# A change to a kernel

A Trainium2 kernel in raw Bass. Each change is traced through the code before it is run; then its result is given, and at the end why.

## The inputs

From the reference program:

~~~python
D_MODEL = 1024
BATCH = 1
SEQ = 1024
DEPTH = 2
DEC_BATCH = 1
DEC_SEQ = 64
PAST_LEN = 512
CHUNK = 64
WIDTH_A = 512
WIDTH_B = 512
MIX_WIDTH = WIDTH_A + WIDTH_B
SSM_GROUP_CH = 16
SSM_GROUPS = WIDTH_A // SSM_GROUP_CH
SSM_STATE = 64
POOL_WINDOWS = (2, 4, 8, 16)
POOL_GROUPS = len(POOL_WINDOWS)
POOL_GROUP_CH = WIDTH_B // POOL_GROUPS
POOL_HIST = max(POOL_WINDOWS) - 1
D_FF = 4 * D_MODEL
RMS_EPS = 1e-5
DT_MIN = 1e-3
DT_MAX = 1e-1
kernel_name = "s5_pool_hybrid_stream_step"
_drawn_inputs = setup_inputs
def setup_inputs(seed: int = 0) -> dict:
    key = jax.random.key(seed)
    ks = jax.random.split(key, 24)
    f32 = jnp.float32
    nrm = lambda k, s, sc: jax.random.normal(k, s, f32) * sc
    n_idx = jnp.arange(SSM_STATE, dtype=f32)
    lam_re = -0.5 + 0.01 * jax.random.normal(ks[5], (DEPTH, SSM_GROUPS, SSM_STATE), f32)
    lam_im = math.pi * n_idx[None, None, :] + 0.01 * jax.random.normal(ks[6], (DEPTH, SSM_GROUPS, SSM_STATE), f32)
    log_dt = jax.random.uniform(ks[7], (DEPTH, SSM_GROUPS), f32, math.log(DT_MIN), math.log(DT_MAX))
    return {
        "x_prompt": nrm(ks[0], (BATCH, SEQ, D_MODEL), 1.0),
        "x_sample": nrm(ks[1], (DEC_BATCH, DEC_SEQ, D_MODEL), 1.0),
        "state_ssm_re": nrm(ks[2], (DEPTH, DEC_BATCH, SSM_GROUPS, SSM_STATE), 0.1),
        "state_ssm_im": nrm(ks[3], (DEPTH, DEC_BATCH, SSM_GROUPS, SSM_STATE), 0.1),
        "state_pool": nrm(ks[4], (DEPTH, DEC_BATCH, POOL_HIST, WIDTH_B), 1.0),
        "g_mix": 1.0 + nrm(ks[8], (DEPTH, D_MODEL), 0.02),
        "g_ffn": 1.0 + nrm(ks[9], (DEPTH, D_MODEL), 0.02),
        "w_in": nrm(ks[10], (DEPTH, D_MODEL, MIX_WIDTH), D_MODEL ** -0.5),
        "ssm_lambda_re": lam_re,
        "ssm_lambda_im": lam_im,
        "ssm_log_dt": log_dt,
        "ssm_b_re": nrm(ks[11], (DEPTH, SSM_GROUPS, SSM_STATE, SSM_GROUP_CH), (2 * SSM_GROUP_CH) ** -0.5),
        "ssm_b_im": nrm(ks[12], (DEPTH, SSM_GROUPS, SSM_STATE, SSM_GROUP_CH), (2 * SSM_GROUP_CH) ** -0.5),
        "ssm_c_re": nrm(ks[13], (DEPTH, SSM_GROUPS, SSM_GROUP_CH, SSM_STATE), (2 * SSM_STATE) ** -0.5),
        "ssm_c_im": nrm(ks[14], (DEPTH, SSM_GROUPS, SSM_GROUP_CH, SSM_STATE), (2 * SSM_STATE) ** -0.5),
        "ssm_d": nrm(ks[15], (DEPTH, WIDTH_A), 1.0),
        "w_glu": nrm(ks[16], (DEPTH, WIDTH_A, WIDTH_A), WIDTH_A ** -0.5),
        "w_pool": nrm(ks[17], (DEPTH, POOL_GROUPS, POOL_GROUP_CH, POOL_GROUP_CH), POOL_GROUP_CH ** -0.5),
        "pool_scale": 1.0 + nrm(ks[18], (DEPTH, WIDTH_B), 0.05),
        "w_out": nrm(ks[19], (DEPTH, MIX_WIDTH, D_MODEL), MIX_WIDTH ** -0.5),
        "w_ff1": nrm(ks[20], (DEPTH, D_MODEL, D_FF), D_MODEL ** -0.5),
        "w_ff2": nrm(ks[21], (DEPTH, D_FF, D_MODEL), D_FF ** -0.5),
        "g_final": 1.0 + nrm(ks[22], (D_MODEL,), 0.02),
    }
def setup_inputs(seed=0):
    import zlib
    import numpy as np
    out = dict(_drawn_inputs(seed))
    spreads = {}
    factors = {'ssm_lambda_re': 3.14, 'ssm_c_re': 3.127, 'ssm_c_im': 3.169, 'g_final': 2.815}
    for name, (base, spread) in spreads.items():
        noise = np.random.default_rng([zlib.crc32(name.encode()), seed]).standard_normal(out[name].shape)
        drawn = base * np.exp(spread * noise) if base else spread * noise
        out[name] = __import__('jax').numpy.asarray(drawn.astype(out[name].dtype))
    for name, factor in factors.items():
        out[name] = (out[name] * factor).astype(out[name].dtype)
    return out
~~~

## The kernel

This version passes the check below. Parts that the changes do not touch are left out, as marked.

~~~python
from contextlib import ExitStack
import numpy as np
import concourse.bass as bass
from concourse import mybir
F32 = mybir.dt.float32
F32R = mybir.dt.float32r
ALU = mybir.AluOpType
ACT = mybir.ActivationFunctionType
P = 128
DM = 1024
LAYERS = 2
SEQ, DSEQ = 1024, 64
BLK = 8
JP, JS = SEQ // BLK, DSEQ // BLK
J = JP + JS
JW = J + 1
T = BLK * J
KD = DM // P
KA = 4
DFF = 4 * DM
GROUPS, CH, ST = 32, 16, 64
GP = GROUPS // 2
EPS = 1e-5
CHUNKS = ((0, 3), (3, 6), (6, 8))
WIDE = 3 * J
B_WIN, B_WOB, B_GLU, B_WOA, B_FF = 0, 8, 12, 14, 18
# ... lines 27 to 33 stand in the diff
C_M = 48
C_BRE = C_M + NM * GP
C_BIM, C_CRE, C_CIM = C_BRE + 256, C_BRE + 512, C_BRE + 768
C_ID = C_BRE + 1024
C_HIST = C_ID + 128
C_RC = C_HIST + 64
NPP = C_RC + 64
L_FFN, L_NEXT, L_SCALE, NLP = 0, 8, 16, 20
# ... lines 42 to 48 left out
def small_numbers():
    order = []
# ... lines 51 to 54 left out
    def kernels(l, q):
        order.extend(("kernel", l, q, gl) for gl in range(2))
    def drives(l, q):
        order.extend(("drive", l, 4 * q + g) for g in range(4))
    sums(0)
    for t in range(2, 8):
        if 3 <= t < 7:
            drives(0, t - 3)
        if t < 6:
# ... lines 64 to 69 stand in the diff
        kernels(1, q)
# ... lines 71 to 76 stand in the diff
def hybrid_trunk(nc, x_in, w_blocks, w_pool, prep_in, gain0, layer_in, dstate_in,
                 y_out, pool_out, ssm_out):
    x_hist = nc.dram_tensor("x_kept", (KD, P, T), F32, kind="Internal").ap()
# ... lines 80 to 85 left out
    SM = small_numbers()
    with ExitStack() as ctx:
        base = ((nc.sbuf_base + 31) // 32) * 32
        words = (nc.sbuf_usable_end - base) // 4
        def at(name, offset, shape, dt=F32):
            assert offset + int(np.prod(shape[1:])) <= words, name
            return nc.alloc_sbuf_tensor_at(name, list(shape), dt, offset=base + 4 * offset)
        def sem(name):
            return ctx.enter_context(nc.semaphore(name))
        x = at("x", 0, [P, KD, T])
        ub = at("ub", 0, [P, KA, BLK, J + 4])
        s0 = at("pool_s0", 4480, [P, BLK, J + 4])
# ... lines 98 to 103 stand in the diff
        decay = at("decay_rows", 7424, [P, 4, 2, JW])
        xq0 = at("x_quarter_0", 0, [P, 2, 4, BLK, CH])
# ... lines 106 to 113 stand in the diff
        ghi = at("hidden_high", G, [P, KA, T], F32R)
        glo = at("hidden_low", G + 4352, [P, KA, T], F32R)
        ublk = at("u_blocks", G, [P, GROUPS, J])
        w = at("states", G + 4352, [P, GP, 2, JW])
        ya = at("y_a", G + 4352, [P, KA, T])
        yah = at("y_a_high", G, [P, KA, T], F32R)
        yal = at("y_a_low", G + 4352, [P, KA, T], F32R)
# ... lines 121 to 166 left out
        R = E + 8704
        raw = at("w_raw", R, [P, 2, 1024])
        whi = at("w_high", R + 2048, [P, 2, 1024], F32R)
        wlo = at("w_low", R + 4096, [P, 2, 1024], F32R)
# ... lines 171 to 177 left out
        S = A + 3264
        ones = at("ones", S, [P, P])
        g0 = at("gain_0", S + 128, [P, KD])
        lp = at("layer_params", S + 136, [P, NLP])
# ... lines 182 to 185 left out
        ps = [ctx.enter_context(nc.psum_tensor(f"tile{i}", [P, 3, 512], F32)) for i in range(2)]
        sm = [ctx.enter_context(nc.psum_tensor(f"small{i}", [P, 512], F32)) for i in range(2)]
        raw_landed = [sem(f"raw_landed{i}") for i in range(2)]
        whi_made = sem("whi_made")
        wlo_made = sem("wlo_made")
        tile_done = sem("tile_done")
        tile_free = sem("tile_free")
        small_done = sem("small_done")
        small_free = sem("small_free")
        carry_done = sem("carry_done")
        carry_free = sem("carry_free")
        const_in = sem("const_in")
        x_in_s = [sem(f"x_in{i}") for i in range(KD)]
        sq_made = sem("sq_made")
# ... lines 200 to 210 left out
        lp_in = sem("lp_in")
        ph_in = sem("ph_in")
        wp_in = sem("wp_in")
# ... lines 214 to 228 left out
        ua_made = sem("ua_made")
        ua_out = sem("ua_out")
        ublk_in = [sem(f"ublk_in{i}") for i in range(4)]
# ... lines 232 to 238 stand in the diff
        scan_v = sem("scan_v")
        decay_made = sem("decay_made")
# ... lines 241 to 257 left out
        def f32(ap):
            return ap.bitcast(F32)
        def halves(tile, flat, also=()):
            yield (tile[:, 0:2, 0:WIDE], flat[:, 0:2 * WIDE].rearrange("p (c n) -> p c n", c=2),
                   *(a[:, 0:2 * WIDE].rearrange("p (c n) -> p c n", c=2) for a in also))
            yield (tile[:, 2, 0:2 * J], flat[:, 2 * WIDE:T], *(a[:, 2 * WIDE:T] for a in also))
        class Steps:
            def __init__(self, eng, semaphore):
                self.eng, self.sem, self.n = eng, semaphore, 0
            def __call__(self, ins):
                ins.then_inc(self.sem, 1)
# ... lines 269 to 272 left out
        def ff1_tile(l, cc, m):
            return l * NT + T_FF + 12 * cc + m
        def ff2_tile(l, cc, m):
            return l * NT + T_FF + 12 * cc + KA + m
        def ff_block(l, cc, n):
            return l * NB + B_FF + 8 * cc + n
        def w_parts(b):
            hi, lo = (whi_last, wlo_last) if b >= LAYERS * NB - 2 else (whi, wlo)
            return hi[:, b % 2, :], lo[:, b % 2, :]
        def last_tile(i):
# ... lines 283 to 288 stand in the diff
        def _(sp):
            def fetch(b):
                l, n = divmod(b, NB)
                if b > 1:
                    sp.wait_ge(wlo_made, b - 1)
                cc, n = divmod(n - B_FF, 8)
                if cc < 0 or n < KA:
                    src = w_blocks[b if cc < 0 else l * NB + B_FF + 16 * (cc // 2) + KA * (cc % 2) + n]
                    sp.dma_start(raw[:, b % 2, :], src).then_inc(raw_landed[b % 2], 16)
                else:
                    m = l * NB + B_FF + 16 * (cc // 2) + KD + 2 * (n - KA)
                    cols = slice(512 * (cc % 2), 512 * (cc % 2) + 512)
                    sp.dma_start(raw[:, b % 2, :].rearrange("p (a n) -> p a n", a=2),
                                 w_blocks[m:m + 2, :, cols].rearrange("a p n -> p a n")
                                 ).then_inc(raw_landed[b % 2], 16)
# ... lines 304 to 319 left out
            def load_more(l):
                sp.dma_start(prep_of[l].pp[:, C_BRE:], prep_in[l, :, C_BRE:C_HIST]).then_inc(bc_in, 16)
                sp.dma_start(dd[:, :], dstate_in[l]).then_inc(dd_in, 16)
            sp.dma_start(g0[:, :], gain0).then_inc(const_in, 16)
            sp.dma_start(prep_of[0].pp[:, 0:C_BRE], prep_in[0, :, 0:C_BRE]).then_inc(pp_in, 16)
# ... lines 325 to 327 left out
            for l in range(LAYERS):
                LB, LT = l * NB, l * NT
                for b in range(2, B_FF + 2):
                    if 4 <= b < 8:
                        store_u(l, b - 4)
                    fetch(LB + b)
                    if b == 3:
# ... lines 335 to 347 stand in the diff
                    if LB + b < LAYERS * NB:
                        fetch(LB + b)
                    if l == 0 and b == B_FF + 2:
                        sp.wait_ge(zlo_made, KA)
                        sp.wait_ge(st_v, 4)
                        load_prep(1)
                    if l == 0 and b == B_FF + 8 * 7 + 3:
                        sp.wait_ge(rot_out, 16)
                        sp.wait_ge(bt_out, 64)
                        sp.wait_ge(cy_out, 256)
                        sp.wait_ge(k_out, 256)
                        sp.dma_start(rot[:, :, :, :, :].rearrange("p h i g j -> p (h i g j)"), rot_dram).then_inc(rot_in, 16)
                        sp.dma_start(bt_all[:, :, :, :], bt_dram).then_inc(bt_in, 16)
# ... lines 361 to 367 left out
        def _(pe):
            def products(tile, slot, col, k, xh, xl, first, last):
                for n, (wt, xt) in enumerate(((whi, xh), (whi, xl), (wlo, xh))):
                    lhs = wt[:, slot, col * P:(col + 1) * P]
                    for c, (a, b) in enumerate(CHUNKS):
                        mm = pe.matmul(ps[tile][:, c, 0:(b - a) * J], lhs, xt[:, k, a * J:b * J],
                                       start=(first and n == 0), stop=(last and n == 2))
                return mm
            def product(tile, slot, col0, n_k, xh, xl, ready=None, backwards=False):
                order = list(range(n_k))[::-1] if backwards else list(range(n_k))
                for k in order:
                    if ready:
                        ready(k)
                    mm = products(tile, slot, col0 + k, k, xh, xl, k == order[0], k == order[-1])
                mm.then_inc(tile_done, 1)
            def tile_at(n):
                pe.wait_ge(tile_free, n + 1)
            def block_at(b):
                pe.wait_ge(wlo_made, b + 1)
            def small_at(n):
                pe.wait_ge(small_free, n + 1)
                return sm[n % 2]
# ... lines 390 to 398 left out
            def turns(l, q):
                d = prep_of[l]
                pe.wait_ge(x_quart, l * 4 + q + 1)
                for ri in range(2):
                    out = small_at(SM["turn", l, q, ri])
                    for g in range(4):
                        mm = pe.transpose(out[:, g * P:(g + 1) * P],
# ... lines 406 to 408 left out
            def kernels(l, q):
# ... lines 410 to 412 left out
                for g in range(4):
                    for ri, b in enumerate((d.bbr, d.bbi)):
                        for gl in range(2):
                            rows = slice(ST * gl, ST * gl + ST)
                            mm = pe.matmul(outs[gl][0:CH, g * P:(g + 1) * P], b[rows, 4 * q + g, :],
# ... lines 418 to 421 left out
            def drives(l, q):
                pe.wait_ge(ublk_in[q], 16 * BLK * (l + 1))
                if l == 0:
                    pe.wait_ge(small_free, SM["turn", 0, q, 1] + 1 + 2)
                elif q == 0:
                    pe.wait_ge(bt_in, 16)
                for g in range(4):
                    n = SM["drive", l, 4 * q + g]
                    out = small_at(n)
                    bt = stage0[:, g] if l == 0 else bt_all[:, 4 * q + g]
                    for ri in range(2):
                        for gl in range(2):
                            mm = pe.matmul(out[ST * gl:ST * gl + ST, ri * J:(ri + 1) * J],
                                           bt[:, ri, ST * gl:ST * gl + ST],
                                           ublk[:, 2 * (4 * q + g) + gl, :], start=True, stop=True)
                    mm.then_inc(small_done, 1)
# ... lines 438 to 443 stand in the diff
                    tile_at(1)
                    for k in range(KD):
# ... lines 446 to 449 left out
                        mm = products(0, 0, k, k, hhi, hlo, k == 0, k == KD - 1)
                        if k == KD - 1:
                            mm.then_inc(tile_done, 1)
# ... lines 453 to 457 left out
                    products(1, 1, KD - 1, KD - 1, hhi, hlo, False, True).then_inc(tile_done, 1)
                if l == 0:
                    first_tiles()
                for t in range(0 if l else 2, KD):
# ... lines 462 to 472 left out
                    if l == 0:
                        if 3 <= t < 7:
                            drives(0, t - 3)
# ... lines 476 to 508 stand in the diff
                    for u in range(4 * q, 4 * q + 4, 2):
                        for gl in range(2):
                            if u:
                                pe.wait_ge(carry_free, l * GP + u + gl - 1)
                            for i in range(2):
                                pe.matmul(sm[gl][:, i * J:(i + 1) * J], kin[:, 2 * (u + i) + gl, :],
                                          ublk[:, 2 * (u + i) + gl, :], start=(i == 0), stop=False)
                        for i in range(2):
                            for ri in range(2):
                                for gl in range(2):
                                    rows = slice(ST * gl, ST * gl + ST)
                                    mm = pe.matmul(sm[gl][:, i * J:(i + 1) * J], cy[rows, u + i, ri, :],
# ... lines 521 to 551 stand in the diff
                    for k in range(KA - 1):
                        if n == 0:
                            pe.wait_ge(zlo_made, l * KA + k + 1)
                        products(n, 0, KA * n + k, k, zhi, zlo, k == 0, False)
                pe.wait_ge(zlo_made, l * KA + KA)
                for n in range(2):
                    products(n, 0, KA * n + KA - 1, KA - 1, zhi, zlo, False, True).then_inc(tile_done, 1)
                for n in range(2, KA):
                    half_tile(B_GLU, T_GLU, n, zhi, zlo)
                for n in range(KD):
                    half_tile(B_WOA, T_WOA, n, yah, yal, None if n else lambda k: pe.wait_ge(ya_made, l * KA + k + 1))
                pe.wait_ge(carry_free, l * GP + GP)
# ... lines 564 to 605 left out
            def last_products(i, ks):
                _, m, cols, out = last_tile(i)
                wh, wl = w_parts(ff_block(1, NC - 1, KA + m // 2))
                for k in ks:
                    lhs = slice((KA * (m % 2) + k) * P, (KA * (m % 2) + k + 1) * P)
                    for n, (wt, xt) in enumerate(((wh, ghi), (wh, glo), (wl, ghi))):
                        mm = pe.matmul(out, wt[:, lhs], xt[:, k, cols],
# ... lines 613 to 627 left out
            for i in range(4, 3 * KD):
                if i >= 6:
                    pe.wait_ge(last_free, i - 5)
                if i < KD and i % 2 == 0:
                    block_at(ff_block(1, NC - 1, KA + i // 2))
# ... lines 633 to 635 left out
            last_sum(2)
        @block.scalar
# ... lines 638 to 643 stand in the diff
                if b < LAYERS * NB:
                    act.wait_ge(tile_done, last_tile + 1)
                    split_hi(b)
            def finish(m, phase, gain, keep):
# ... lines 648 to 650 left out
                act.activation(dst[:, :], x[:, m, :], ACT.Square).then_inc(sq_made, 1)
                if gain is not None:
                    act.activation(hhi[:, m, :], x[:, m, :], ACT.Copy, scale=gain[:, m:m + 1]).then_inc(hhi_made, 1)
                if keep is not None:
                    act.dma_start(keep, x[:, m, :]).then_inc(x_kept, 16)
            def roots(phase):
                for c, (a, b) in enumerate(CHUNKS):
                    n = SM["sum", phase, c]
                    act.wait_ge(small_done, n + 1)
                    act.activation(rms[:, a * J:b * J], sm[n % 2][:, 0:(b - a) * J], ACT.Sqrt,
                                   scale=1.0 / DM, bias=eps_col[:, :]).then_inc(small_free, 1)
            def turns(l, q):
# ... lines 663 to 670 left out
                for ri in range(2):
                    n = SM["turn", l, q, ri]
                    act.wait_ge(small_done, n + 1)
                    act.activation(d.bt[:, :, ri, :], sm[n % 2][:, :].rearrange("p (g n) -> p g n", n=P),
                                   ACT.Copy).then_inc(small_free, 1)
            def kernels(l, q):
# ... lines 677 to 681 left out
                for gl in range(2):
                    n = SM["kernel", l, q, gl]
                    act.wait_ge(small_done, n + 1)
                    act.activation(d.kst[:, gl, :, :], sm[n % 2][0:CH, :].rearrange("p (g n) -> p g n", n=P),
                                   ACT.Copy).then_inc(small_free, 1)
            def drives(l, q):
                for g in range(4 * q, 4 * q + 4):
                    n = SM["drive", l, g]
# ... lines 690 to 695 stand in the diff
                act.wait_ge(tables_made, l + 1)
                for a, b in ((1, JP), (JP + 1, JW)):
                    act.activation(decay[:, :, :, a:b],
                                   rmag[:, 4 * q:4 * q + 4].unsqueeze(2).unsqueeze(3).broadcast_to([P, 4, 2, b - a]),
                                   ACT.Copy).then_inc(decay_made, 1)
                if q == 0:
                    act.activation(decay[:, :, :, 0:JP + 1:JP],
                                   eps_col[:, :].unsqueeze(2).unsqueeze(3).broadcast_to([P, 4, 2, 2]),
                                   ACT.Copy, scale=0.0).then_inc(decay_made, 1)
# ... lines 705 to 719 left out
            for m in range(KD):
# ... lines 721 to 728 left out
                act.activation(((tr, ts)[m % 2] if m else rms)[:, :], x[:, m, :], ACT.Square).then_inc(sq_made, 1)
            act.wait_ge(ones_set, 1)
            def raw_tile(t):
                act.wait_ge(tile_done, t + 1)
                act.wait_ge(first_added, KD - 1)
                for pt_, out in halves(ps[t], (tr, ts)[t][:, :]):
                    ins = act.activation(out, pt_, ACT.Copy)
                ins.then_inc(tile_free, 1)
            for l in range(LAYERS):
                LB, LT = l * NB, l * NT
                for t in range(KD):
                    if l == 0 and t == 0:
# ... lines 741 to 747 stand in the diff
                        if 3 <= t < 7:
                            drives(0, t - 3)
                        if 2 <= t < 6:
# ... lines 751 to 756 stand in the diff
                        if t == 1:
                            act.wait_ge(x_kept, 16 * KD)
                            decays(1, 0)
                        if 2 <= t < 6:
# ... lines 761 to 776 stand in the diff
                    for u in range(4 * q, 4 * q + 4):
                        act.wait_ge(carry_done, l * GP + u + 1)
                        g = 2 * (u - u % 2) + u % 2
                        act.activation(ublk[:, g:g + 3:2, :], sm[u % 2][:, 0:2 * J].rearrange("p (n j) -> p n j", j=J),
                                       ACT.Copy).then_inc(carry_free, 1)
                    act.wait_ge(carry_free, l * GP + 4 * q + 4)
                    for tau in range(BLK):
                        act.dma_start(ya_dram[q * P:(q + 1) * P, tau, :].rearrange("(g c) j -> c g j", c=CH),
                                      ublk[CH * tau:CH * tau + CH, 8 * q:8 * q + 8, :]).then_inc(ya_out[q], 16)
# ... lines 786 to 788 left out
                def z(q):
                    act.wait_ge(gelu_made, l * KA + q + 1)
                    act.activation(zhi[:, q, :], ya[:, q, :], ACT.Copy).then_inc(z_made, 1)
                if l == 0:
# ... lines 793 to 796 left out
                    wob_ahead(1)
                    carried(1)
                    wob_ahead(2)
                    decays(0, 3)
                    gelus(0)
                    carried(2)
                    gelus(1)
                    carried(3)
                else:
                    decays(1, 3)
                    carried(0)
                    carried(1)
                    wob_ahead(0)
                    carried(2)
                    wob_ahead(1)
                    gelus(0)
                    carried(3)
                    gelus(1)
                    wob_ahead(2)
                act.wait_ge(st_v, l * 4 + 4)
                z(0)
                gelus(2)
                z(1)
                z(2)
                gelus(3)
                z(3)
                wob_ahead(3)
                for m in range(KA):
                    act.wait_ge(tile_done, LT + T_GLU + m + 1)
                    for pt_, out in halves(ps[m % 2], (tr, ts)[m % 2][:, :]):
                        ins = act.activation(out, pt_, ACT.Sigmoid)
                    ins.then_inc(sig_made, 1)
                    if m % 2:
                        ahead(LB + B_GLU + m // 2 + 2, LT + T_GLU + m)
                    act.wait_ge(tile_free, LT + T_GLU + m + 1 + 2)
                    act.activation(yah[:, m, :], ya[:, m, :], ACT.Copy).then_inc(yah_made, 1)
# ... lines 833 to 862 left out
            def last_roots(c):
# ... lines 864 to 866 left out
                act.activation(rms[:, a * J:b * J], sm[n % 2][:, 0:(b - a) * J], ACT.Sqrt,
                               scale=1.0 / DM, bias=eps_col[:, :]).then_inc(small_free, 1)
            for j in range(2):
                ahead(ff_block(1, NC - 1, KA + 2 + j), ff1_tile(1, NC - 1, KA - 1))
            for i in range(3 * KD):
                c, m, cols, _ = last_tile(i)
# ... lines 873 to 875 left out
                act.activation(((tr, ts)[m % 2] if m else rms)[:, cols], x[:, m, cols], ACT.Square).then_inc(sq_made, 1)
# ... lines 877 to 882 left out
        @block.vector
        def _(v):
            step = Steps(v, dve)
            v.sem_inc(tile_free, 2)
            def tt(out, a, b, op):
                step(v.tensor_tensor(out, a, b, op))
            def ttw(out, a, b, op):
# ... lines 890 to 895 stand in the diff
                    v.tensor_tensor(lo, raw[:, b % 2, :], f32(hi), ALU.subtract).then_inc(wlo_made, 1)
            def low_h(m, n, gain):
                v.wait_ge(hhi_made, n + 1)
                v.scalar_tensor_tensor(hlo[:, m, :], x[:, m, :], gain[:, m:m + 1], f32(hhi[:, m, :]),
                                       ALU.mult, ALU.subtract).then_inc(h_made, 1)
            def add_first(m):
                v.wait_ge(sq_made, m + 1)
# ... lines 903 to 905 left out
            def inverse(phase):
                for c, (a, b) in enumerate(CHUNKS):
                    v.wait_ge(small_free, SM["sum", phase, c] + 1 + 2)
# ... lines 909 to 1038 left out
            def carry_weights(l, q):
                d = prep_of[l]
                if q:
                    v.wait_ge(small_done, SM["kernel", l, q - 1, 1] + 1)
                    v.wait_ge(cy_out, 32 * (l * 4 + q))
                cr = d.pp[:, C_CRE:C_CRE + 256].rearrange("p (g c) -> p g c", c=CH)
                ci = d.pp[:, C_CIM:C_CIM + 256].rearrange("p (g c) -> p g c", c=CH)
                pr, pi = (t[:, BLK:2 * BLK + 1, 4 * q:4 * q + 4].rearrange("p m g -> p g m").unsqueeze(3)
                          .broadcast_to([P, 4, BLK + 1, CH]) for t in (d.pwr, d.pwi))
                t0, t1 = (d.pt[:, i, :].rearrange("p (g m c) -> p g m c", m=BLK + 1, c=CH) for i in range(2))
                ab = [[t[:, 4 * q:4 * q + 4, :].unsqueeze(2).broadcast_to([P, 4, BLK + 1, CH]) for t in pair]
                      for pair in ((cr, ci), (d.nci, cr))]
                step.wait()
                tt(t0, pr, ab[0][0], ALU.mult)
                tt(t1, pi, ab[0][1], ALU.mult)
                step.wait()
                tt(d.yq[:, 0, :, :, :], t0, t1, ALU.subtract)
                step.wait()
                tt(t0, pr, ab[1][0], ALU.mult)
                tt(t1, pi, ab[1][1], ALU.mult)
                step.wait()
                v.tensor_tensor(d.yq[:, 1, :, :, :], t0, t1, ALU.subtract).then_inc(y_quart, 1)
                v.wait_ge(y_quart, l * 4 + q + 1)
# ... lines 1062 to 1075 left out
            def pooled(l, k):
                step.wait()
                step(v.memset(s0[:, :, 0:1], 0.0))
                step(v.memset(s1[:, :, 0:1], 0.0))
                step.wait()
                src = ub[:, k, :, :]
                for n in range(k + 1):
                    d = 1 << n
                    dst = (s0, s1)[n % 2][:, :, :]
                    if d < BLK:
                        tt(dst[:, d:BLK, :], src[:, d:BLK, :], src[:, 0:BLK - d, :], ALU.add)
                    m = min(d, BLK)
                    tt(dst[:, 0:m, 1:J + 4], src[:, 0:m, 1:J + 4], src[:, BLK - m:BLK, 0:J + 3], ALU.add)
                    step.wait()
                    src = dst
                tt(src[:, :, 2:4], src[:, :, 2:4],
                   ph[:, 64 + 16 * k:64 + 16 * k + 16].rearrange("p (t j) -> p t j", j=2), ALU.mult)
                step.wait()
                v.scalar_tensor_tensor(ub[:, k, :, 2:J + 4], src[:, :, 2:J + 4], 0.5 ** (k + 1),
                                       ub[:, k, :, 2:J + 4], ALU.mult, ALU.subtract).then_inc(diff_made, 1)
                v.wait_ge(diff_made, l * KA + KA - k)
# ... lines 1097 to 1159 left out
            for l in range(LAYERS):
                LB, LT = l * NB, l * NT
                def win_a(t):
# ... lines 1163 to 1165 left out
                    for pt_, out, r in halves(ps[t % 2], (tr, ts)[t % 2][:, :], (rms[:, :],)):
                        ins = v.tensor_tensor(out, pt_, r, ALU.mult)
# ... lines 1168 to 1174 left out
                def win_b(t):
# ... lines 1176 to 1184 left out
                    for ch, (a, b) in (((0, 2), (0, 6)), ((2, 3), (6, 8))):
                        nt = (b - a) // (ch[1] - ch[0])
                        src = ps[t % 2][:, ch[0]:ch[1], 0:nt * J].rearrange("p c (t j) -> p c t j", j=J)
                        r = rms[:, a * J:b * J].rearrange("p (c t j) -> p c t j", t=nt, j=J)
                        dst = ub[:, k, a:b, :].rearrange("p (c t) j -> p c t j", t=nt)
                        for f, g in ((slice(0, JP), slice(2, JP + 2)), (slice(JP, J), slice(JP + 4, J + 4))):
                            ins = v.tensor_tensor(dst[:, :, :, g], src[:, :, :, f], r[:, :, :, f], ALU.mult)
                    ins.then_inc(tile_free, 1)
                    v.wait_ge(tile_free, LT + t + 1 + 2)
# ... lines 1194 to 1208 stand in the diff
                        ins = v.tensor_tensor(xt, pt_, xt, ALU.add)
# ... lines 1210 to 1215 stand in the diff
                if l == 0:
                    split_lo(2)
                    inverse(0)
                    first_u(0)
                    first_u(1)
                    split_lo(3)
                    drive_weights(0, 0)
                    carry_weights(0, 0)
# ... lines 1224 to 1233 left out
                    split_lo(6)
# ... lines 1235 to 1237 left out
                    rotations(0, 2)
                    split_lo(7)
                    carry_weights(0, 2)
# ... lines 1241 to 1280 stand in the diff
                    win_a(1)
                    win_a(2)
                    pre(1, 0)
# ... lines 1284 to 1289 left out
                    pooled(1, 3)
                    post(1, 1, scratch)
                    win_b(5)
                    pooled(1, 2)
                    pre(1, 2)
                    win_b(6)
# ... lines 1296 to 1313 stand in the diff
                    v.tensor_tensor(zlo[:, q, :], ya[:, q, :], f32(zhi[:, q, :]), ALU.subtract).then_inc(zlo_made, 1)
                wob(KD - 1)
                split_lo(LB + B_WOB + 3 + 2)
                for m in range(KA):
                    v.wait_ge(sig_made, l * KA + m + 1)
                    v.tensor_tensor(ya[:, m, :], ya[:, m, :], (tr, ts)[m % 2][:, :], ALU.mult).then_inc(tile_free, 1)
                    if m % 2:
                        split_lo(LB + B_GLU + m // 2 + 2)
                    v.wait_ge(yah_made, l * KA + m + 1)
                    v.tensor_tensor(yal[:, m, :], ya[:, m, :], f32(yah[:, m, :]), ALU.subtract).then_inc(ya_made, 1)
# ... lines 1324 to 1329 left out
                for cc in range(NC):
                    for m in range(KA):
                        n = ff1_tile(l, cc, m)
                        v.wait_ge(tile_done, n + 1)
                        for pt_, out, r in halves(ps[n % 2], tr[:, :], (rms[:, :],)):
                            ins = v.scalar_tensor_tensor(out, pt_, 0.0, r, ALU.max, ALU.mult)
# ... lines 1336 to 1396 left out
        def _(pool):
# ... lines 1398 to 1430 left out
                pool.wait_ge(ya_out[q], 16 * BLK * (l + 1))
                pool.dma_start(ya[:, q, :], ya_dram[q * P:(q + 1) * P].rearrange("a t j -> a (t j)")
                               ).then_inc(ya_in[q], 16)
# ... lines 1434 to 1439 stand in the diff
                pool.wait_ge(st_v, l * 4 + 4)
                pool.dma_start(ssm_out[l], fin[:, :, :, :].rearrange("p s r g -> p (s r g)")).then_inc(fin_out, 16)
            pool.wait_ge(zero_set, 1)
# ... lines 1443 to 1452 left out
            pool.wait_ge(tile_done, KD)
# ... lines 1454 to 1559 left out
~~~

## The check

Each version is built for the chip and then run in the instruction-level simulator with its race detector on. The run must end, and the outputs must be finite and agree with the reference within bounds. A version can fail by a data race, a semaphore race, a deadlock, NaN or inf, wrong values, a read of memory that it has not written, or a refusal by the build. The simulator fills memory that was never written with NaN and refuses most reads of bytes that still belong to an earlier tile.

## Change 1, to the kernel above

~~~diff
--- before.py
+++ after.py
@@ -27,7 +27,7 @@
 FFC = DFF // P // KD
 NC = 2 * FFC
 NB = B_FF + 2 * KD * FFC
-T_WIN, T_POOL, T_WOB, T_GLU, T_WOA, T_FF = 0, 8, 12, 20, 24, 32
+T_WIN, T_WOB, T_GLU, T_WOA, T_FF = 0, 8, 16, 20, 28
 NT = T_FF + NC * (KA + KD)
 NM = 17
 C_LRE, C_LIM, C_LDT = 0, 16, 32
@@ -64,6 +64,8 @@
             turns(0, t - 2)
         if t in KERNEL_AFTER:
             kernels(0, KERNEL_AFTER[t])
+        if t == 5:
+            order.append(("mix", 0))
     sums(1)
     for q in range(4):
         turns(1, q)
@@ -71,6 +73,7 @@
     sums(2)
     for q in range(4):
         drives(1, q)
+    order.append(("mix", 1))
     sums(3)
     sums(4)
     return {name: n for n, name in enumerate(order)}
@@ -98,6 +101,7 @@
         s1 = at("pool_s1", 5600, [P, BLK, J + 4])
         scratch = at("dve_products", 4480, [P, 4, 4 * J])
         wp = at("w_pool_sb", 6720, [P, KA, P])
+        ident = at("identity", 8520, [P, P])
         hist = at("hist_out", 7232, [P, KA, BLK, 2, 2])
         fin = at("final_states", 7360, [P, 2, 2, GP])
         stage0 = at("bt_stage_0", 7424, [P, 4, 2, P])
@@ -106,8 +110,8 @@
         H = KD * T
         hhi = at("h_high", H, [P, KD, T], F32R)
         hlo = at("h_low", 2 * H, [P, KD, T], F32R)
-        ybh = at("y_b_high", H, [P, KA, T], F32R)
-        ybl = at("y_b_low", H + 4352, [P, KA, T], F32R)
+        dhi = at("pooled_high", H, [P, KA, T], F32R)
+        dlo = at("pooled_low", H + 4352, [P, KA, T], F32R)
         cy = at("carry_weights", 2 * H, [P, GP, 2, P])
         kin = at("intra_weights", 2 * H + 4096, [P, GROUPS, P])
         G = 3 * H
@@ -232,7 +236,11 @@
         hist_made = sem("hist_made")
         hist_out_s = sem("hist_out_s")
         diff_made = sem("diff_made")
-        ybh_made = sem("ybh_made")
+        mix_step = sem("mix_step")
+        mix_made = sem("mix_made")
+        fold_done = sem("fold_done")
+        dhi_made = sem("dhi_made")
+        dlo_made = sem("dlo_made")
         x_back = [sem(f"x_back{i}") for i in range(KD)]
         cy_in = [sem(f"cy_in{i}") for i in range(4)]
         kin_in = [sem(f"kin_in{i}") for i in range(4)]
@@ -283,6 +291,15 @@
             c, m = divmod(i, KD)
             a, b = CHUNKS[c]
             return c, m, slice(a * J, b * J), ps[i % 6 // 3][:, i % 3, 0:(b - a) * J]
+        def fold_of(b):
+            l, n = divmod(b, NB)
+            return l * KA + n - B_WOB if B_WOB <= n < B_WOB + KA else None
+        def folded(slot, half):
+            return (sm[half][:, :].rearrange("p (k n m) -> p k n m", k=2, n=2),
+                    slot.rearrange("p (n k m) -> p k n m", n=2, k=KA)[:, 2 * half:2 * half + 2])
+        def no_gaps(k):
+            for f, g in ((slice(0, JP), slice(2, JP + 2)), (slice(JP, J), slice(JP + 4, J + 4))):
+                yield (lambda flat: flat[:, k, :].rearrange("p (t j) -> p t j", j=J)[:, :, f]), ub[:, k, :, g]
         PREP_CHUNKS = {cc: cc - 3 for cc in range(3, 7)}
         block = ctx.enter_context(nc.Block())
         @block.sync
@@ -335,13 +352,15 @@
                         sp.wait_ge(h_made, l * 16 + 8)
                         sp.dma_start(lp[:, :], layer_in[l]).then_inc(lp_in, 16)
                         sp.dma_start(ph[:, :], prep_in[l, :, C_HIST:NPP]).then_inc(ph_in, 16)
+                        sp.wait_ge(sq_made, 16 * l + 8)
                         if l:
                             sp.wait_ge(x_kept, 16 * KD)
                         sp.dma_start(wp[:, :, :].rearrange("p k d -> p (k d)"), w_pool[l]).then_inc(wp_in, 16)
+                        sp.dma_start(ident[:, :], prep_in[l, :, C_ID:C_ID + P]).then_inc(wp_in, 16)
                     if 4 <= b < 8:
                         turn_u(l, b - 4)
                     if b == B_WOB + 3:
-                        sp.wait_ge(tile_free, LT + T_POOL + KA + 2)
+                        sp.wait_ge(dlo_made, KA * (l + 1))
                         for m in range(6):
                             sp.dma_start(x[:, m, :], (x_in, x_hist)[l][m]).then_inc(x_back[m], 16)
                 for b in range(B_FF + 2, NB + 2):
@@ -438,6 +457,27 @@
             pe.wait_ge(ones_set, 1)
             for l in range(LAYERS):
                 LB, LT = l * NB, l * NT
+                def mixes():
+                    pe.wait_ge(wp_in, 32 * (l + 1))
+                    out = small_at(SM["mix", l])
+                    for k in range(KA):
+                        mm = pe.transpose(out[:, k * P:(k + 1) * P], wp[:, k, :], ident[:, :])
+                    mm.then_inc(small_done, 1)
+                def fold(i):
+                    b = LB + B_WOB + i
+                    pe.wait_ge(raw_landed[b % 2], 16 * (b // 2 + 1))
+                    if i == 0:
+                        pe.wait_ge(mix_made, l + 1)
+                        pe.wait_ge(small_free, (SM["kernel", 0, 2, 1], SM["mix", 1])[l] + 1 + 2)
+                    else:
+                        pe.wait_ge(wlo_made, b)
+                    if i == 1 and l == 0:
+                        pe.wait_ge(small_free, SM["kernel", 0, 3, 1] + 1 + 2)
+                    block = raw[:, b % 2, :].rearrange("p (n k m) -> p k n m", n=2, k=KA)
+                    for k in range(KA):
+                        mm = pe.matmul(folded(raw[:, b % 2, :], k // 2)[0][:, k % 2], wp[:, k, :], block[:, k],
+                                       start=True, stop=True)
+                    mm.then_inc(fold_done, 1)
                 def first_tiles():
                     block_at(0)
                     tile_at(0)
@@ -476,33 +516,41 @@
                         if 2 <= t < 6:
                             turns(0, t - 2)
                         if t in KERNEL_AFTER:
+                            if t == KD - 1:
+                                pe.wait_ge(wlo_made, LB + B_WOB + 1)
                             kernels(0, KERNEL_AFTER[t])
+                        if t == 5:
+                            mixes()
                     elif 2 <= t < 6:
                         drives(1, t - 2)
-                pe.wait_ge(wp_in, 16 * (l + 1))
-                for i in range(KA):
-                    k = KA - 1 - i
-                    tile_at(LT + T_POOL + i)
-                    pe.wait_ge(diff_made, l * KA + i + 1)
-                    for c, (a, b) in enumerate(CHUNKS):
-                        out = ps[i % 2][:, c, 0:(b - a) * J].rearrange("p (t j) -> p t j", j=J)
-                        pe.matmul(out[:, :, 0:JP], wp[:, k, :], ub[:, k, a:b, 2:2 + JP], start=True, stop=True)
-                        mm = pe.matmul(out[:, :, JP:J], wp[:, k, :], ub[:, k, a:b, JP + 4:J + 4],
-                                       start=True, stop=True)
-                    mm.then_inc(tile_done, 1)
+                        if t == 5:
+                            mixes()
+                    if t >= KD - 2:
+                        fold(t - (KD - 2))
                 def half_tile(b0, t0, n, xh, xl, ready=None, backwards=False):
                     if n % 2 == 0:
                         block_at(LB + b0 + n // 2)
                     tile_at(LT + t0 + n)
                     product(n % 2, n // 2 % 2, KA * (n % 2), KA, xh, xl, ready, backwards)
                 def wob(n):
-                    half_tile(B_WOB, T_WOB, n, ybh, ybl, None if n else
-                              lambda k: pe.wait_ge(tile_free, LT + T_POOL + KA - k + 2), True)
+                    half_tile(B_WOB, T_WOB, n, dhi, dlo)
+                def first_wobs():
+                    block_at(LB + B_WOB)
+                    for n in range(2):
+                        tile_at(LT + T_WOB + n)
+                        for k in range(KA - 1, 0, -1):
+                            if n == 0:
+                                pe.wait_ge(dlo_made, l * KA + KA - k)
+                            products(n, 0, KA * n + k, k, dhi, dlo, k == KA - 1, False)
+                    pe.wait_ge(dlo_made, l * KA + KA)
+                    for n in range(2):
+                        products(n, 0, KA * n, 0, dhi, dlo, False, True).then_inc(tile_done, 1)
                 def carry(q):
                     if q == 0:
                         pe.wait_ge(small_free, SM["drive", l, GP - 1] + 1 + 2)
                         if l == 0:
                             pe.wait_ge(small_free, SM["kernel", 0, 3, 1] + 1 + 2)
+                    pe.wait_ge(wlo_made, LB + B_WOB + (3, 3, 4, 4)[q])
                     pe.wait_ge(kin_in[q], 16 * BLK * (l + 1))
                     pe.wait_ge(cy_in[q], 16 * (l + 1))
                     pe.wait_ge(st_v, l * 4 + q + 1)
@@ -521,31 +569,26 @@
                                                    w[rows, u + i, ri, 0:J], start=False, stop=(i == 1 and ri == 1))
                                     if i == 1 and ri == 1:
                                         mm.then_inc(carry_done, 1)
+                first_wobs()
+                fold(2)
+                wob(2)
                 if l == 0:
-                    wob(0)
-                    wob(1)
-                    wob(2)
-                    carry(0)
                     wob(3)
-                    wob(4)
-                    carry(1)
-                    wob(5)
-                    carry(2)
-                    wob(6)
-                    carry(3)
+                carry(0)
+                if l == 1:
+                    wob(3)
+                wob(4)
+                pe.wait_ge(carry_free, l * GP + 4)
+                fold(3)
+                wob(5)
+                carry(1)
+                wob(6)
+                carry(2)
+                if l == 0:
                     wob(7)
-                else:
-                    carry(0)
-                    wob(0)
-                    carry(1)
-                    wob(1)
-                    wob(2)
-                    carry(2)
-                    wob(3)
-                    wob(4)
-                    carry(3)
-                    for n in range(5, 8):
-                        wob(n)
+                carry(3)
+                if l == 1:
+                    wob(7)
                 block_at(LB + B_GLU)
                 for n in range(2):
                     tile_at(LT + T_GLU + n)
@@ -638,6 +681,14 @@
         def _(act):
             act.sem_inc(small_free, 2)
             def split_hi(b):
+                i = fold_of(b)
+                if i is not None:
+                    act.wait_ge(fold_done, i + 1)
+                    for half in range(2):
+                        bank, part = folded(whi[:, b % 2, :], half)
+                        ins = act.activation(part, bank, ACT.Copy)
+                    ins.then_inc(whi_made, 1)
+                    return
                 act.wait_ge(raw_landed[b % 2], 16 * (b // 2 + 1))
                 act.activation(w_parts(b)[0], raw[:, b % 2, :], ACT.Copy).then_inc(whi_made, 1)
             def ahead(b, last_tile):
@@ -690,6 +741,16 @@
                     act.wait_ge(small_done, n + 1)
                     act.activation(w[:, g, :, 0:J], sm[n % 2][:, 0:2 * J].rearrange("p (r j) -> p r j", j=J),
                                    ACT.Copy).then_inc(small_free, 1)
+            def mixes(l):
+                act.wait_ge(lp_in, 16 * (l + 1))
+                n = SM["mix", l]
+                act.wait_ge(small_done, n + 1)
+                for k in range(KA):
+                    act.activation(wp[:, k, :], sm[n % 2][:, k * P:(k + 1) * P], ACT.Copy,
+                                   scale=lp[:, L_SCALE + k:L_SCALE + k + 1]).then_inc(mix_step, 1)
+                act.wait_ge(mix_step, KA * (l + 1))
+                act.sem_inc(small_free, 1)
+                act.sem_inc(mix_made, 1)
             def decays(l, q):
                 if l * 4 + q:
                     act.wait_ge(scan_v, l * 4 + q)
@@ -741,7 +802,8 @@
                         roots(0)
                     if l == 0 and t < 2:
                         raw_tile(t)
-                    ahead(LB + t + 2, LT + t)
+                    if t < KD - 2:
+                        ahead(LB + t + 2, LT + t)
                     if l and t == 0:
                         roots(2 * l)
                     if l == 0:
@@ -751,6 +813,8 @@
                             turns(0, t - 2)
                         if t in KERNEL_AFTER:
                             kernels(0, KERNEL_AFTER[t])
+                        if t == 5:
+                            mixes(0)
                         if t == 6:
                             decays(0, 0)
                     else:
@@ -761,16 +825,19 @@
                             drives(1, t - 2)
                         if 2 <= t < 4:
                             decays(1, t - 1)
+                        if t == 5:
+                            mixes(1)
+                    if t >= KD - 2:
+                        ahead(LB + t + 2, LT + t)
                 act.wait_ge(hist_made, l * KA + KA)
                 act.dma_start(pool_out[l], hist[:, :, :, :, :].rearrange("p k t n j -> p (k t n j)")
                               ).then_inc(hist_out_s, 16)
-                act.wait_ge(lp_in, 16 * (l + 1))
                 for i in range(KA):
                     k = KA - 1 - i
-                    act.wait_ge(tile_done, LT + T_POOL + i + 1)
-                    for pt_, out in halves(ps[i % 2], ybh[:, k, :]):
-                        ins = act.activation(out, pt_, ACT.Copy, scale=lp[:, L_SCALE + k:L_SCALE + k + 1])
-                    ins.then_inc(ybh_made, 1)
+                    act.wait_ge(diff_made, l * KA + i + 1)
+                    for at_cols, frames in no_gaps(k):
+                        ins = act.activation(at_cols(dhi), frames, ACT.Copy)
+                    ins.then_inc(dhi_made, 1)
                 def wob_ahead(i):
                     ahead(LB + B_WOB + i + 2, LT + T_WOB + 2 * i + 1)
                 def carried(q):
@@ -890,6 +957,14 @@
                 step.wait()
                 tt(out, a, b, op)
             def split_lo(b):
+                if fold_of(b) is not None:
+                    v.wait_ge(whi_made, b + 1)
+                    for half in range(2):
+                        bank, part = folded(wlo[:, b % 2, :], half)
+                        _, high = folded(f32(whi[:, b % 2, :]), half)
+                        ins = v.tensor_tensor(part, bank, high, ALU.subtract)
+                    ins.then_inc(wlo_made, 1)
+                    return
                 if b < LAYERS * NB:
                     v.wait_ge(whi_made, b + 1)
                     hi, lo = w_parts(b)
@@ -1194,15 +1269,14 @@
                     for n, e in ((0, JP), (1, J + 2)):
                         ins = v.tensor_copy(hist[:, k, :, n, :], ub[:, k, :, e:e + 2])
                     ins.then_inc(hist_made, 1)
-                    if l:
+                    if l and t < KD - 1:
                         split_lo(LB + t + 2)
-                def y_b(i):
+                def pooled_low(i):
                     k = KA - 1 - i
-                    v.wait_ge(ybh_made, l * KA + i + 1)
-                    for pt_, out, hi in halves(ps[i % 2], ybl[:, k, :], (f32(ybh[:, k, :]),)):
-                        ins = v.scalar_tensor_tensor(out, pt_, lp[:, L_SCALE + k:L_SCALE + k + 1], hi,
-                                                     ALU.mult, ALU.subtract)
-                    ins.then_inc(tile_free, 1)
+                    v.wait_ge(dhi_made, l * KA + i + 1)
+                    for at_cols, frames in no_gaps(k):
+                        ins = v.tensor_tensor(at_cols(dlo), frames, f32(at_cols(dhi)), ALU.subtract)
+                    ins.then_inc(dlo_made, 1)
                 def add_to_x(n, m):
                     v.wait_ge(tile_done, n + 1)
                     for pt_, xt in halves(ps[n % 2], x[:, m, :]):
@@ -1210,6 +1284,8 @@
                     ins.then_inc(tile_free, 1)
                 def wob(m):
                     v.wait_ge(x_back[m], 16 * (l + 1))
+                    if m == 0:
+                        v.wait_ge(lp_in, 16 * (l + 1))
                     add_to_x(LT + T_WOB + m, m)
                     if m % 2 and m < 7:
                         split_lo(LB + B_WOB + m // 2 + 2)
@@ -1241,40 +1317,39 @@
                     fix_kernel(0, 1)
                     pooled(0, 3)
                     win_b(6)
+                    carry_weights(0, 3)
                     split_lo(8)
-                    carry_weights(0, 3)
                     pooled(0, 2)
                     fix_kernel(0, 2)
                     pooled(0, 1)
                     win_b(7)
-                    v.wait_ge(lp_in, 16)
-                    y_b(0)
+                    pooled_low(0)
+                    pooled_low(1)
+                    pooled_low(2)
+                    pooled(0, 0)
+                    pooled_low(3)
                     split_lo(9)
-                    pooled(0, 0)
-                    y_b(1)
                     fix_kernel(0, 3)
-                    y_b(2)
-                    y_b(3)
                     pre(0, 0, late)
+                    wob(0)
+                    wob(1)
                     scan(0, 0)
-                    wob(0)
                     post(0, 0)
-                    wob(1)
                     pre(0, 1, late)
+                    wob(2)
                     scan(0, 1)
-                    wob(2)
+                    wob(3)
                     post(0, 1)
-                    wob(3)
                     rotations(0, 3, late)
                     pre(0, 2, late)
+                    wob(4)
                     scan(0, 2)
-                    wob(4)
                     post(0, 2)
                     wob(5)
                     pre(0, 3, late)
                     scan(0, 3)
+                    wob(6)
                     post(0, 3)
-                    wob(6)
                 else:
                     inverse(2)
                     win_a(0)
@@ -1296,18 +1371,20 @@
                     pooled(1, 1)
                     scan(1, 2)
                     win_b(7)
-                    v.wait_ge(lp_in, 32)
-                    y_b(0)
+                    pooled_low(0)
+                    pooled_low(1)
+                    pooled_low(2)
                     pooled(1, 0)
-                    for i in range(1, KA):
-                        y_b(i)
+                    pooled_low(3)
+                    split_lo(LB + 9)
                     post(1, 2)
                     wob(0)
+                    wob(1)
                     pre(1, 3, late)
                     scan(1, 3)
-                    wob(1)
+                    wob(2)
                     post(1, 3)
-                    for m in range(2, KD - 1):
+                    for m in range(3, KD - 1):
                         wob(m)
                 for q in range(KA):
                     v.wait_ge(z_made, l * KA + q + 1)
@@ -1434,6 +1511,7 @@
             def x_last_back(l):
                 pool.wait_ge(hist_out_s, 16 * (l + 1))
                 pool.wait_ge(fin_out, 16 * (l + 1))
+                pool.wait_ge(fold_done, KA * (l + 1))
                 for m in range(6, KD):
                     pool.dma_start(x[:, m, :], (x_in, x_hist)[l][m]).then_inc(x_back[m], 16)
             def states_out(l):
~~~

### Trace

1. Hunks in order.
- Constants: T_POOL goes; T_WOB, T_GLU, T_WOA, T_FF become 8, 16, 20, 28.
- `small_numbers`: one "mix" entry per layer.
- SBUF: `ident` at 8520; `dhi`/`dlo` take the `ybh`/`ybl` bytes.
- Semaphores: mix_step, mix_made, fold_done, dhi_made, dlo_made; ybh_made goes. Helpers `fold_of`, `folded`, `no_gaps`.
- SP: wait on sq_made, ident load on wp_in, x_back now after dlo_made.
- PE: pool matmuls removed; `mixes`, `fold` (fills sm[0] and sm[1] outside the numbering), `first_wobs`, new order of wob/fold/carry.
- Act: fold branch in `split_hi`, `mixes`, late `ahead` for t=6,7, dhi copies.
- DVE: fold branch in `split_lo`, `pooled_low`, new orders.
- Pool queue: wait on fold_done before x[6], x[7].

2. Space. J=136, T=1088. `decay` is 7424+4·2·137=8520, so `ident` takes 8520..8648, inside x[:,7,:] (7616..8704). Do readers of x[7] still run when ident lands? SP waits `h_made, l*16+8` (the low halves, which follow the high halves), then `sq_made, 16*l+8`, and x_kept in layer 1. All three readers are covered. At the end, `pool.wait_ge(fold_done, KA * (l + 1))` puts the return of x[7] after the transposes and folds, since PE matmuls complete in program order.

3. wp in place. Is wp overwritten while being transposed? Act waits small_done from the last transpose, writes four scaled copies, waits `mix_step, KA*(l+1)`, then increments small_free and mix_made. The sequencer increment therefore follows completion. wp_in totals 32 per layer, as the wait asks.

4. Algebra. wp[:,k,:] becomes [d, c] scaled by scale[d] per partition; `pe.matmul(out, wp, block)` gives sum over d of wp[c,d]·scale[d]·W[d,m]. That is the folded weight. Each half is 2·2·128=512 fp32, one full bank. DVE's subtract takes one PSUM input, which the Trainium skill permits (at most one PSUM tensor input). Values and operands stand.

5. Removed waits. The pool matmuls read `ub`; the x_back loads over `ub` waited on their evacuation. Now `dlo_made, KA*(l+1)` follows Act's and DVE's last reads of `ub`, because `pooled_low` waits on dhi_made first. Act's lp_in wait moved into `mixes`; DVE's moved to `wob` with m==0. The body of `fix_kernel`, now after the last `pooled_low`, is left out.

6. Numbering. PE, Act and `small_numbers` all place mix after the turns of t=5 (layer 0) and after the drives (layer 1). The values of KERNEL_AFTER are left out; the waits on kernel (0,2,1) and (0,3,1) presume t=6 and t=7. For t=7 PE waits `wlo_made, LB + B_WOB + 1` before kernels(0,3), which protects fold 0's banks.

7. The folds by hand in layer 1, with LB=NB=82.
- fold(0): block 90, after mix_made. Act's late `ahead(LB+8, LT+6)` splits it.
- fold(1): block 91, waits wlo_made ≥ 91, so block 90 is read out.
- first_wobs uses block 90.
- fold(2): block 92, waits wlo_made ≥ 92, so block 91 is done; DVE supplies that with `split_lo(LB + 9)`.
- wob(2) uses block 91.
- carry(0) then executes `pe.wait_ge(wlo_made, LB + B_WOB + (3, 3, 4, 4)[q])`, which is ≥ 93: block 92's low half must exist.

8. Who makes block 92's low half? DVE's `split_lo(LB + t + 2)` reaches at most LB+8, then LB+9 is explicit, and `wob(1)` calls `split_lo(LB + B_WOB + 0 + 2)` = block 92. Its fold branch waits `whi_made, b + 1` = 93. Which Act call makes that high half? The t loop ends at LB+9; the next is `wob_ahead(0)`, which is `ahead(LB + B_WOB + 2, LT + T_WOB + 1)`.

9. Where does `wob_ahead(0)` stand on Act in layer 1? No hunk touches that branch. It reads `decays(1, 3)`, `carried(0)`, `carried(1)`, `wob_ahead(0)`, `carried(2)`. `carried(0)` begins with `act.wait_ge(carry_done, l * GP + u + 1)`: with GP=16, carry_done ≥ 17. Layer 0's carries give 16; the seventeenth comes only from PE's carry(0) of layer 1.

10. The ring closes: PE's carry(0) waits for wlo_made 93; DVE's split waits for whi_made 93; Act reaches that only behind carry_done 17; that comes from PE's carry(0). Could another route raise any of these? wlo_made rises once per block, in `split_lo`; whi_made only in `split_hi`; carry_done only inside `carry`. Each queue issues in order, so nothing steps over the blocked wait. The old PE order, carry(0) before wob(0), matched this Act order; the new one does not.

11. Layer 0, met first. PE issues first_wobs, fold(2), wob(2), wob(3), carry(0). Act's opening lines for layer 0 are left out, so the place of `wob_ahead(0)` there is not visible. DVE issues wob(0) and wob(1) before scan(0,0), hence the split of block 10 precedes the state carry(0) needs.

12. Bank reuse in fold(3). carry(1) waits only for count 3, not 4, after fold(3) filled both banks. In layer 0, `st_v` from post(0,1) follows `wob(3)` with split_lo(11) on DVE's strict FIFO, so it is ordered. In layer 1, post(1,1) runs long before, so carry(1) could overwrite fold(3)'s banks before they are split. That conflict lies beyond the point where carry(0) stops, so it is not reached.

13. Weighing. The wait ring of layer 1 is present on every schedule and comes before the possible bank conflict of carry(1). Layer 0 shows no fault in visible lines. The expected failure is a deadlock among PE, Act and DVE at carry(0) of layer 1.

Verdict before the run: it deadlocks (chance of passing: 4 in 100).

### Result

The version deadlocked.

~~~text
DeadlockException: Deadlock detected!
simulate(): machine quiescent with 9 timeline(s) still parked — deadlock:
  Core 0: PL waits for DVE, DVE waits for PL.
  Core 0: PL is stuck at I-17756 (DMACopy, kernel.py:1519): st_v (Sem181) is 3 and must be >= 4. DVE I-15694 (TensorCopy, kernel.py:1216) would add 1, but comes 13 instructions after I-15677, where DVE is stuck; 4 more instructions would add to it.
  Core 0: DVE is stuck at I-15677 (EventSemaphore, just before kernel.py:1283): x_back6 (Sem169) is 0 and must be >= 16. PL I-17760 (DMACopy, kernel.py:1516) would add 16, but comes 2 instructions after I-17756, where PL is stuck; 1 more instruction would add to it.
  Core 0: PE is stuck at I-1868 (EventSemaphore, just before kernel.py:562): st_v (Sem181) is 3 and must be >= 4. DVE I-15694 (TensorCopy, kernel.py:1216) would add 1, but comes 13 instructions after I-15677, where DVE is stuck; 4 more instructions would add to it.
  Core 0: ACT is stuck at I-14015 (Activation, kernel.py:847): carry_done (Sem108) is 12 and must be >= 13. PE I-1880 (Matmult, kernel.py:568) would add 1, but comes 11 instructions after I-1868, where PE is stuck; 19 more instructions would add to it.
  Core 0: SP is stuck at I-228 (DMACopy, kernel.py:314): wlo_made (Sem103) is 13 and must be >= 14. DVE I-15710 (TensorTensor, kernel.py:971) would
~~~

## Trying a fix

DVE is parked in layer 0's `wob(6)`: `x_back6` is 0. The Pool queue would load x[6] only behind its own wait for `st_v` 4, because `x_last_back` waits for `fin_out` and `fin` (7360..7424) lies in x[6]. `st_v` stays 3: change 1 moved `wob(6)` ahead of `post(0, 3)`. PE's and ACT's waits follow; SP's line is cut. The repair must restore `post(0, 3)` before `wob(6)`; loading x[6] early would overwrite `fin`. Layer 1 has another order fault, steps 7 to 10: `wob_ahead(0)` must precede `carried(0)`. Step 12's bank conflict needs `carry(1)` to wait for count 4, so `wob_ahead(1)` must precede `carried(1)`, after `carried(0)` because `fold(3)` waits for `carry_free`.

~~~diff
--- before.py
+++ after.py
@@ -551,5 +551,5 @@
                         if l == 0:
                             pe.wait_ge(small_free, SM["kernel", 0, 3, 1] + 1 + 2)
-                    pe.wait_ge(wlo_made, LB + B_WOB + (3, 3, 4, 4)[q])
+                    pe.wait_ge(wlo_made, LB + B_WOB + (3, 4, 4, 4)[q])
                     pe.wait_ge(kin_in[q], 16 * BLK * (l + 1))
                     pe.wait_ge(cy_in[q], 16 * (l + 1))
@@ -872,9 +872,9 @@
                 else:
                     decays(1, 3)
+                    wob_ahead(0)
                     carried(0)
+                    wob_ahead(1)
                     carried(1)
-                    wob_ahead(0)
                     carried(2)
-                    wob_ahead(1)
                     gelus(0)
                     carried(3)
@@ -1349,6 +1349,6 @@
                     pre(0, 3, late)
                     scan(0, 3)
+                    post(0, 3)
                     wob(6)
-                    post(0, 3)
                 else:
                     inverse(2)
~~~

Layer 0's `post(0, 3)` now needs nothing from x[6], and `fin` can leave before x[6] returns. In layer 1, ACT splits block 92 before `carried(0)` and block 93 after it, so both counts that PE awaits can be reached. `fold(3)` needs `wob(4)`, whose tile DVE frees in `wob(2)` after `scan(1, 3)`; `decays(1, 3)` stands earlier on ACT, so no ring forms. Left-out Pool order and layer 1 memory reuse remain the risk; passing is likely. Chance of passing: 80 in 100.

The patched version passed the check.

The pass confirms the three hunks together; none was tried alone, and a chip ran none. The DVE hunk removes the ring that the messages report, and folding is kept. The other two hunks answer faults that were found by reading and that no run had shown. The count of 4 is needed in layer 1, where PE's `wob(5)` waits only for the tile that DVE frees in `wob(3)` before `split_lo(LB + 11)`; in layer 0 the `st_v` order already supplied it.

## Why change 1 failed

A queue issues in order, so a wait may not depend on another queue's instruction that itself waits for something later on the first queue. The code gives the rule: the return of x[6] stands behind the state output on the Pool queue, and that output behind `post(0, 3)`. The kernel's old DVE order, `post(0,3)` and then `wob(6)`, protected these lines. The waits are real semaphores, so a chip would hang as well (not run).

The trace in hindsight. Right outcome, wrong cause: the run never left layer 0. Step 11 came nearest but stopped at `scan(0,0)` and never followed DVE on to `wob(6)` or checked x_back6. False is step 13, "The expected failure is a deadlock among PE, Act and DVE at carry(0) of layer 1". Also false there is "Layer 0 shows no fault in visible lines": the new place of `wob(6)`, the `fin_out` wait of `x_last_back` and the `st_v` wait before the `ssm_out` DMA are all printed.

The layer 1 ring of steps 8 to 10 recounts correctly (93, 93, 17), but no run reached it unpatched. The patched version removes it by placing `wob_ahead(0)` ahead of `carried(0)`. Step 12's possible bank conflict is closed as well, since `carry(1)` now waits for the split of `fold(3)`'s block. Step 11 leaned on left-out lines, and so did step 6, and both said so.

To carry over. When a change reorders steps on one engine, list what each moved step waits for and follow that wait through every other queue, here x_back6 to fin_out to st_v, to see whether it ends in a step now placed later on the same engine. Finish the earlier layer's order before settling on a fault in the later one.
